# A change to a kernel

A Trainium2 kernel in raw Bass. Each change is traced through the code before it is run; then its result is given, and at the end why.

## The inputs

From the reference program:

~~~python
D_MODEL = 1024
BATCH = 1
SEQ = 128
DEPTH = 2
DEC_BATCH = 1
DEC_SEQ = 512
PAST_LEN = 128
GRID_W = 64
NORM_EPS = 1e-6
D_FF = 4 * D_MODEL
N_EVEN = (DEPTH + 1) // 2
N_ODD = DEPTH // 2
HEAD_DIM = 64
A_HEADS = 8
A_KV_HEADS = 2
A_WIDTH = A_HEADS * HEAD_DIM
A_KV_WIDTH = A_KV_HEADS * HEAD_DIM
Q_BLOCK = 128
ROPE_THETA = 10000.0
ATTN_SCALE = HEAD_DIM ** -0.5
B_HEADS = 8
B_DK = 64
B_DV = 64
B_FDIM = B_HEADS * B_DK
B_VDIM = B_HEADS * B_DV
B_CHUNK = 64
AB_SIZES = (A_WIDTH, A_KV_WIDTH, A_KV_WIDTH, B_FDIM, B_FDIM, B_FDIM, B_VDIM, B_VDIM)
AB_IN = A_WIDTH + 2 * A_KV_WIDTH + 3 * B_FDIM + 2 * B_VDIM
AB_OUT = A_WIDTH + B_VDIM
C_N = 64
C_HEADS = D_MODEL // C_N
DECAY_LORA = 64
AAA_LORA = 64
GATE_LORA = 128
LN_X_EPS = 64e-5
kernel_name = 'hybrid_dit_gqa_hgrn2_rwkv7_step'
~~~

The reference program's inputs, by name, type and shape:

~~~text
x_prompt: float32 [1, 128, 1024]
x_sample: float32 [1, 512, 1024]
cache_attn_k: float32 [1, 1, 128, 2, 64]
cache_attn_v: float32 [1, 1, 128, 2, 64]
state_hgrn_fwd: float32 [1, 1, 8, 64, 64]
state_hgrn_bwd: float32 [1, 1, 8, 64, 64]
state_rwkv_fwd: float32 [1, 1, 16, 64, 64]
state_rwkv_bwd: float32 [1, 1, 16, 64, 64]
c: float32 [1, 1024]
c_ctx: float32 [1024]
ada_w: float32 [2, 1024, 6144]
ada_b: float32 [2, 6144]
norm1_w: float32 [2, 1024]
norm2_w: float32 [2, 1024]
ab_w_in: float32 [1, 1024, 3328]
ab_w_out: float32 [1, 1024, 1024]
attn_q_norm: float32 [1, 64]
attn_k_norm: float32 [1, 64]
hgrn_lb: float32 [2, 512]
hgrn_g_norm: float32 [1, 64]
rwkv_mix: float32 [1, 6, 1024]
rwkv_wr: float32 [1, 1024, 1024]
rwkv_wk: float32 [1, 1024, 1024]
rwkv_wv: float32 [1, 1024, 1024]
rwkv_wo: float32 [1, 1024, 1024]
rwkv_w0: float32 [1, 2, 1024]
rwkv_w1: float32 [1, 2, 1024, 64]
rwkv_w2: float32 [1, 2, 64, 1024]
rwkv_a0: float32 [1, 2, 1024]
rwkv_a1: float32 [1, 2, 1024, 64]
rwkv_a2: float32 [1, 2, 64, 1024]
rwkv_g1: float32 [1, 1024, 128]
rwkv_g2: float32 [1, 128, 1024]
rwkv_k_k: float32 [1, 1024]
rwkv_k_a: float32 [1, 1024]
rwkv_r_k: float32 [1, 16, 64]
rwkv_ln_w: float32 [1, 1024]
rwkv_ln_b: float32 [1, 1024]
mlp_w1: float32 [2, 1024, 4096]
mlp_w2: float32 [2, 4096, 1024]
~~~

## The kernel

This version passes the check below. Parts that the changes do not touch are left out, as marked.

~~~python
from contextlib import ExitStack
import numpy as np
import concourse.bass as bass
from concourse import mybir
F32 = mybir.dt.float32
F32R = mybir.dt.float32r
ALU = mybir.AluOpType
ACT = mybir.ActivationFunctionType
AXX = mybir.AxisListType.X
P = 128
D = 1024
KT = D // P
NS, NP_ = 512, 128
T = NS + NP_
# ... lines 15 to 63 left out
U_X, U_H = 0, 8
# ... lines 65 to 67 left out
U_R, U_RK, U_RV, U_MID, U_XI = 16, 24, 32, 40, 43
RING = 65 * T
SLOT = 4096
ARENA = RING + 2 * SLOT
# ... lines 72 to 84 left out
def program(nc, a, o):
    with ExitStack() as ctx:
# ... lines 87 to 103 left out
        def S(name):
            if name not in sems:
                sems[name] = ctx.enter_context(nc.semaphore(name))
            return sems[name]
        def unit(u, n=1):
            return AR[:, u * T:(u + n) * T] if n == 1 else AR[:, u * T:(u + n) * T].rearrange("p (u t) -> p u t", u=n)
        def flat(off, n):
            return AR[:, off:off + n]
# ... lines 112 to 136 left out
        V, A, G = nc.vector, nc.scalar, nc.gpsimd
# ... lines 138 to 195 left out
        def load_blocks(sp, name, after=lambda i: None, skip=0):
            for i, (w, kt, n, _) in enumerate(stages[name]):
                if i < skip:
                    continue
                b = first_block[name] + i
                if b >= ADA_FIRST:
                    sp.wait_ge(S("tile_product"), tiles_upto[b - 3 if b < ADA_FIRST + 2 else b - 1])
                dst = slot(b, kt, n)
                if w in ("lora_w1", "lora_a1"):
                    src = a["rwkv_w1" if w == "lora_w1" else "rwkv_a1"][0]
                    parts = [(dst[:, :, 64 * d:64 * d + 64], src[d].rearrange("(k p) n -> p k n", p=P)) for d in range(2)]
                else:
                    parts = [(dst, w)]
                for x, y in parts:
                    sp.dma_start(x, y).then_inc(loaded(b), 16)
                after(i)
# ... lines 212 to 221 left out
        def products(pe, name, act, each=None, after=lambda n: None):
            n = first_tile[name]
            for i, (_, kt, cn, tiles) in enumerate(stages[name]):
# ... lines 225 to 227 left out
                for kind, j, _x in tiles:
                    pb = 2 * (n % 2)
                    if n - first_tile[name] >= 2:
                        pe.wait_ge(S("tile_evacuated"), n - 1)
# ... lines 232 to 253 left out
                    last.then_inc(S("tile_product"), 1)
# ... lines 255 to 321 left out
                act.wait_ge(S("tile_product"), fast_n[f - 2][0] + 1)
# ... lines 323 to 348 left out
            last.then_inc(S("tile_product"), 1)
# ... lines 350 to 356 left out
            act.wait_ge(S("tile_product"), (first_tile["ada1"] + LATE.index((l, b)) if late(l, b) else first_tile["ada0"] + b) + 1)
# ... lines 358 to 373 left out
        def ada_dve(dve, step, l, b0, b1):
# ... lines 375 to 386 left out
            V.memset(SML[:, 20:21], 0.0).then_inc(S("tile_evacuated"), b1 - b0)
        norms = [0]
        NORM_AT = [(24, 25, 26), (U_S, U_S + 1, U_S + 5), (16, 17, 18), (U_S, U_S + 1, U_S + 5)]
        def norm_square(act, i, k, ready, count, first_half=None):
# ... lines 391 to 394 left out
            if first_half:
                c0, after = first_half
                A.activation(to[:, c0:T], x[:, c0:T], ACT.Square)
                act.wait_ge(S(ready), after)
# ... lines 399 to 523 left out
        def mlp_sp(sp, l):
            for n, (grp, kind, b) in enumerate(BLOCKS):
                g = NBLK * l + n
                if n >= 2:
# ... lines 528 to 530 left out
                    else:
                        sp.wait_ge(S("slot_low"), 28 * group_n(l, before) + max(x for x, (d, _j) in enumerate(PREPARED) if d == i) + 1)
# ... lines 533 to 639 left out
        def weight_sums(dve, l, grp, i, part):
            g, n = NBLK * l + 8 * grp + 4 + i, 3 * (4 * group_n(l, grp) + i)
            w = quarters(g)
            if n:
                dve.wait_ge(S("slot_low"), 28 * group_n(l, grp - (i == 0)) + SUMS_DONE[i - 1][part])
# ... lines 645 to 648 left out
            else:
                dve.wait_ge(S("weight_sums"), n + part)
                V.tensor_tensor(SUMS[:, 1 + part], SUMS[:, part], w[:, (0, 2)[part - 1]], ALU.add).then_inc(S("weight_sums"), 1)
# ... lines 652 to 666 left out
        def mlp_act(act, step, l):
# ... lines 668 to 679 left out
            def sums_high(grp, b, part):
                act.wait_ge(S("hidden_sums"), 2 * (4 * group_n(l, grp) + b) + part + 1)
# ... lines 682 to 712 left out
        def mlp_dve(dve, step, l):
# ... lines 714 to 716 left out
            def hidden(grp, b):
# ... lines 718 to 729 left out
                for part in range(2):
                    dve.wait_ge(S("hidden_high"), 4 * n + 3 + part)
                    o = slice(4 + 2 * part, 6 + 2 * part)
                    V.tensor_tensor(HBL[:, b, o, :], h[:, o, :], HBH[:, b, 3 + 2 * part:5 + 2 * part, :], ALU.subtract).then_inc(S("hidden_split"), 1)
# ... lines 734 to 807 left out
        def in_dve(dve, step):
# ... lines 809 to 813 left out
            f0 = fast_first["in"]
            fast_low(dve, f0)
            dve.wait_ge(S("in_split"), KT)
            dve.wait_ge(S("tile_product"), fast_n[f0][0])
# ... lines 818 to 821 left out
            for n in range(n0 + 11, n0 + 31):
# ... lines 823 to 829 left out
                if U_F <= x < U_F + 8:
                    dve.wait_ge(S("tile_evacuated"), n + 1)
                    p = (x - U_F) % 4
                    V.tensor_scalar(unit(x), unit(x), LB[:, 5, p:p + 1], LB[:, 4, p:p + 1], ALU.mult, ALU.add)
                elif i >= 23:
                    dve.wait_ge(S("gate_sigmoid"), i - 22)
                    V.tensor_tensor(in_halves(unit(x)), halves(2 * (n % 2)), in_halves(unit(U_S + n % 2)), ALU.mult).then_inc(S("tile_evacuated"), 1)
        def out_x(name, k):
            return unit((U_MIX if name == "out0" else U_R) + k)
        def residual_dve(dve, name, gate):
            ADA = ADAS[:, int(name[-1]), :, :]
            X = unit(U_X, 8)
            f0 = fast_first[name]
# ... lines 843 to 847 left out
            for n, _, (_, j, m) in tile_list(name):
                dve.wait_ge(S("tile_product"), n + 1)
# ... lines 850 to 853 left out
                ins.then_inc(S("tile_evacuated"), 1)
# ... lines 855 to 859 left out
        def out_splits_act(act, step, name):
            f0 = fast_first[name]
# ... lines 862 to 866 left out
            for k in range(KT):
                if k < 6:
                    fast_high(act, f0 + 2 + k)
                norm_square(act, i, k, "tile_evacuated", first_tile[name] + k + 1)
# ... lines 871 to 873 left out
        def evac_act(act, name, func, tm_dst, after=lambda n: None, gated=lambda x: False):
            first_gated = first_tile["in"] + 23
            for n, i, (kind, j, x) in tile_list(name):
                act.wait_ge(S("tile_product"), n + 1)
                pb = 2 * (n % 2)
                if gated(x) and kind == "cm":
                    if n - first_gated >= 2:
                        act.wait_ge(S("tile_evacuated"), n - 1)
# ... lines 882 to 887 left out
                elif kind == "cm":
# ... lines 889 to 892 left out
                ins.then_inc(S("tile_evacuated"), 1)
                if n + 2 in fast_of and fast_raw(fast_of[n + 2])[0] == name:
                    fast_high(act, fast_of[n + 2])
                after(n)
        VA = unit(U_VA).rearrange("p (t c) -> p t c", t=TT_)
        COS = flat((U_S + 4) * T, NS)
        SIN = flat((U_S + 4) * T + NS, NS)
        KD = flat((U_S + 4) * T + 2 * NS, 2 * 768).rearrange("p (k t) -> p k t", k=2)
        ROPED = flat((U_S + 4) * T + 2 * NS + 2 * 768, NS)
        CK = flat((U_S + 9) * T, 256).rearrange("p (a c) -> p a c", a=2)
        KOUT = flat((U_S + 9) * T + 256, 128)
# ... lines 904 to 906 left out
        def qk_act(act, step, n):
            i = n - first_tile["in"]
            if 10 <= i < 15:
                k = i - 10
                act.wait_ge(S("tile_evacuated"), n + 1)
# ... lines 912 to 924 left out
            if i == 17:
# ... lines 926 to 929 left out
                for kv in range(2):
                    r0 = 64 * kv
                    for half in range(2):
                        h = slice(64 * half, 64 * half + 64)
# ... lines 934 to 969 left out
        def qk_loads(sp):
            sp.wait_ge(S("norm_out"), KT)
            sp.dma_start(flat((U_S + 4) * T, 2 * NS), a["rope"]).then_inc(S("rope_loaded"), 16)
# ... lines 973 to 976 left out
        HALF = [slice(0, 64), slice(64, 128)]
# ... lines 978 to 981 left out
        def attn_pe(pe):
            def scores(m):
# ... lines 984 to 986 left out
                for c0, n, b in ((0, NS, 0), (NS, NP_, 1)) if t < 4 else ((T, NP_, 0),):
                    for h, r in enumerate(HALF):
# ... lines 989 to 999 left out
            def values(m):
# ... lines 1001 to 1005 left out
                vc = slice(64 * (hp // 2), 64 * (hp // 2) + 64)
                for j in range(kt):
                    v = VA[:, 4, vc] if t == 4 else (VA[:, j, vc] if j < 4 else CK[:, 1, vc])
                    for h, r in enumerate(HALF):
# ... lines 1010 to 1087 left out
        h0 = U_H * T
        HGM = flat(h0, 1024).rearrange("p (s d h c) -> p s d h c", s=2, d=2, h=2)
        HKT = flat(h0 + 1024, 512).rearrange("p (s d c) -> p s d c", s=2, d=2)
        HS = flat(h0 + 1536, 2 * 2 * 11 * 64).rearrange("p (s d x v) -> p s d x v", s=2, d=2, x=11)
        HS2 = flat(h0 + 1536 + 2816, 128).rearrange("p (d v) -> p d v", d=2)
        HDEC = flat(h0 + 1536 + 2944, 40).rearrange("p (s d c) -> p s d c", s=2, d=2)
# ... lines 1094 to 1101 left out
        def hgrn_pe(pe):
            def scores(m):
# ... lines 1104 to 1107 left out
                for d in range(2):
                    t = tile_of(i, d)
                    for h in range(2):
                        r = slice(64 * h, 64 * h + 64)
# ... lines 1112 to 1123 left out
            def increments(m):
# ... lines 1125 to 1130 left out
                for d in range(2):
                    t = tile_of(i, d)
                    for x in range(2):
                        c = x if d == 0 else 1 - x
                        cr = slice(64 * c, 64 * c + 64)
                        for h in range(2):
                            r = slice(64 * h, 64 * h + 64)
# ... lines 1138 to 1140 left out
            def outputs(m):
# ... lines 1142 to 1147 left out
                for d in range(2):
                    t = tile_of(i, d)
                    for h, r in enumerate(HALF):
                        mm(PS[r, 3, 128 * d:128 * d + 128], VB[:, t, 128 * p + 64 * h:128 * p + 64 * h + 64],
                           HGM[:, m % 2, d, h, :], start=d == 0, stop=False, shared=True)
                for d in range(2):
                    t = tile_of(i, d)
                    for x in range(2):
                        c = x if d == 0 else 1 - x
                        for h, r in enumerate(HALF):
# ... lines 1158 to 1170 left out
            for m in range(NH_):
# ... lines 1172 to 1180 left out
                elif m + 1 < NH_:
# ... lines 1182 to 1345 left out
        def hgrn_sp(sp):
            def load(p):
                if p >= 2:
                    sp.wait_ge(S("hgrn_out_psum"), 5 * (p - 1))
                for d, n in enumerate(("state_hgrn_fwd", "state_hgrn_bwd")):
# ... lines 1351 to 1358 left out
                    load(p + 2)
            load(0)
            load(1)
# ... lines 1362 to 1368 stand in the diff
                    span[0] += n
                    return span[0] - n
            raise AssertionError("the arena is full")
        def take(n):
            return flat(take_at(n), n)
        XI = [unit(U_XI, 8), unit(U_XI + 8, 8)]
        def blocks4(w=1):
            return take(256 * w).rearrange("p (d w h x) -> p d w h x", d=2, w=w, h=2)
        NSLOT = NCH + 2
        ard_at, bkd_at = take_at(2 * NSLOT * 128), take_at(2 * NSLOT * 128)
        ARD = [flat(ard_at + NSLOT * 128 * d, NSLOT * 128).rearrange("p (c x) -> p c x", c=NSLOT) for d in range(2)]
        BKD = [flat(bkd_at + NSLOT * 128 * d, NSLOT * 128).rearrange("p (c x) -> p c x", c=NSLOT) for d in range(2)]
        st_at = take_at(2 * 11 * 64)
        ST = [flat(st_at + 704 * d, 704).rearrange("p (c v) -> p c v", c=11) for d in range(2)]
        UV = [take(512).rearrange("p (s j v) -> p s j v", s=2, j=4) for _ in range(2)]
        XV = [take(256).rearrange("p (s h v) -> p s h v", s=2, h=2) for _ in range(2)]
        XS = take(128).rearrange("p (d v) -> p d v", d=2)
# ... lines 1386 to 1400 stand in the diff
        P1, P3, IQ, IQ8, NT, Y1, Y2 = (blocks4() for _ in range(7))
        KB = [take(1024).rearrange("p (h d w x) -> p h d w x", h=2, d=2, w=2) for _ in range(2)]
        BTs = [take(512).rearrange("p (h d w x) -> p h d w x", h=2, d=2, w=2) for _ in range(2)]
        R, K = unit(U_R, 8), unit(U_RK, 8)
        RV = unit(U_RV, 8).rearrange("p u t -> p (u t)").rearrange("p (t c) -> p t c", t=TT_)
        MID = unit(U_MID, 3)
        SQ2, RT2 = YS, YS
        MIXES = [(1, 0, 1), (4, 1, 2), (5, 2, 3), (3, 3, 5), (0, 5, 7), (2, 7, 9)]
        def stage_of_block(i):
            return next(s for s, (_, b0, b1) in enumerate(MIXES) if b0 <= i < b1)
        def proj_tiles_upto(s):
            return first_tile["proj"] + sum(len(b[3]) for b in stages["proj"][:MIXES[s][2]])
        def scale_act(act, s, k):
            mrow = MIXES[s][0]
            if k == 0:
                act.wait_ge(S("mix_weights"), 1)
                if s >= 2:
                    act.wait_ge(S("tile_product"), proj_tiles_upto(s - 2))
            act.wait_ge(S("norm_out"), 2 * KT + k + 1)
            A.activation(XI[s % 2][:, k, :], unit(U_H, 8)[:, k, :], ACT.Identity, scale=OMM[:, 8 * mrow + k:8 * mrow + k + 1])\
                .then_inc(S("mix_scaled"), 1)
        def proj_act(act, n):
            for s in range(4):
                if n + 1 == proj_tiles_upto(s):
                    for k in range(KT):
                        scale_act(act, s + 2, k)
        def mix_dve(dve, step, s, k):
            H, xi, c = unit(U_H, 8), XI[s % 2], R_MIX + 8 * MIXES[s][0] + k
            dve.wait_ge(S("mix_scaled"), KT * s + k + 1)
            for g, (t0, n) in enumerate(GROUPS):
# ... lines 1431 to 1433 left out
            ins.then_inc(S("mixed_input"), 1)
        def mix_split(dve, step, s, k):
            x, r = XI[s % 2][:, k, :], s - 4
            dve.wait_ge(S("mixed_input"), KT * s + k + 1)
# ... lines 1438 to 1444 stand in the diff
            f0 = fast_first["proj"]
            for k in range(KT):
                mix_dve(dve, step, 4, k)
                mix_split(dve, step, 4, k)
            fast_low(dve, f0)
            fast_low(dve, f0 + 1)
            for k in range(KT):
                mix_dve(dve, step, 5, k)
                mix_split(dve, step, 5, k)
                if k < 6:
# ... lines 1455 to 1460 stand in the diff
        B_PR = {k: i + 1 for i, k in enumerate(("KB", "D", "N", "XV", "Y1", "BT", "Y2", "Y3"))}
        A_VE = {k: i + 1 for i, k in enumerate(("QD", "QO", "IQ8", "P3"))}
        A_SC = {k: i + 1 for i, k in enumerate(("Q2", "Q4"))}
        A_PO = {k: i + 1 for i, k in enumerate(("P1", "IQ2", "IQ4"))}
        B_VE = {k: i + 1 for i, k in enumerate(("KB", "Y1", "Y2", "Y3"))}
        B_SC = {k: i + 1 for i, k in enumerate(("D", "N", "XV", "BT"))}
# ... lines 1467 to 1493 left out
        ACT_ORDER = ("k_sum", ("y1", -1), "decays2", ("B1", 1), ("A1", 2), "u0", "decays4", "prompt", "bonus", ("decays1", 1), "a", ("B2", 1),
                     "state", "w", ("A2", 2), ("k_square", 1), ("BT", 1), ("decays0", 1), "u1", ("decays3", 1), ("mean", 1), ("var", 1), "final")
        POOL_ORDER = (("A2", 1), ("x1", -1), ("G", 2), ("B0", 1), "x0", ("A1", 2))
        def run_iteration(n, order, tasks, side=None, aux={}):
            for entry in order:
# ... lines 1499 to 1503 left out
                if what in ASIDE:
                    i, q = ASIDE[what]
                    if m % 5 == i and 0 <= m // 5 + q < 8:
                        side((what, m // 5 + q))
                elif what in aux:
# ... lines 1509 to 1511 left out
                elif what[0] in "xusy":
# ... lines 1513 to 1519 left out
        FIRST_ASIDE = [(x, 0) for x in ("prompt", "w", "a", "k_sum")]
        LORA = ("prompt", "w", "a")
        LAST_ASIDE = [(x, 7) for x in ("final", "mean", "var", "gate")]
        def evacuated(eng, item):
            kind, q = item
            sem, val = {"GR": ("b_vector", 4 * q + B_VE["KB"]), "BT": ("b_scalar", 4 * q + B_SC["BT"]), "final": ("rwkv_final", q + 1), "mean": ("rwkv_centred", q + 1),
                        "var": ("rwkv_y_rs", q + 1), "gate": ("rwkv_pair_done", q + 1), "prompt": ("rwkv_sig", 3 * q + 1),
                        "w": ("rwkv_sig", 3 * q + 2), "a": ("rwkv_sig", 3 * q + 3),
# ... lines 1528 to 1530 left out
        def rwkv_pe(pe):
# ... lines 1532 to 1535 left out
            def head_sums(rhs):
                for b, (t0, n) in enumerate(GROUPS):
                    for h, r in enumerate(HALF):
                        ins = mm(PS[r, 6 + b, 0:n], CON[r, C_BD64 + 64 * h:C_BD64 + 64 * h + 64], rhs[r, t0:t0 + n])
                return ins
            def lora(w, c0, t0, n):
                for d, r in enumerate(HALF):
                    for h in range(2):
                        ins = mm(PS[HALF[h], 6 + d, c0:c0 + n], LW[r, w, 64 * h:64 * h + 64], MID[r, w, t0:t0 + n])
                return ins
            def side(item):
                kind, q = item
                if before[0]:
                    evacuated(pe, before[0])
                before[0] = item
                if kind in LORA:
                    pe.wait_ge(S("rwkv_weights"), 64 * (q + 1))
                    if kind == "prompt":
                        lora(0, 0, NS, NP_)
                        lora(1, NP_, NS, NP_).then_inc(S("rwkv_lora"), 1)
                    else:
                        lora("wa".index(kind), 0, 0, NS).then_inc(S("rwkv_lora"), 1)
                elif kind == "k_sum":
                    pe.wait_ge(S("rwkv_k_square"), q + 1)
                    head_sums(SQ).then_inc(S("rwkv_k_sum"), 1)
                elif kind == "state":
                    for d in range(2):
                        for h, r in enumerate(HALF):
                            ins = mm(PS[r, 6, 64 * d:64 * d + 64], STL[r, d, :], CON[r, 64 * h:64 * h + 64])
                    ins.then_inc(S("rwkv_state_psum"), 1)
                elif kind == "final":
                    pe.wait_ge(S("rwkv_state"), 2 * (5 * q + 5))
                    for d in range(2):
                        for h, r in enumerate(HALF):
                            ins = mm(PS[r, 6, 64 * d:64 * d + 64], ST[d][r, 10, :], CON[r, 64 * h:64 * h + 64])
                    ins.then_inc(S("rwkv_final_psum"), 1)
                elif kind == "mean":
                    pe.wait_ge(S("rwkv_ysum"), q + 1)
                    head_sums(YS).then_inc(S("rwkv_mean"), 1)
                elif kind == "var":
                    pe.wait_ge(S("rwkv_yc_square"), q + 1)
                    head_sums(SQ2).then_inc(S("rwkv_var"), 1)
                elif kind == "gate":
                    pe.wait_ge(S("rwkv_gate_weights"), 16 * (q + 1))
                    wide(G2[:, q % 2, :], MID[:, 2, :]).then_inc(S("rwkv_gate"), 1)
                elif kind == "bonus":
                    pe.wait_ge(S("rwkv_bonus_raw"), q + 1)
                    head_sums(BN[q % 2]).then_inc(S("rwkv_bonus_psum"), 1)
                elif kind == "values":
                    for t in range(TT_):
                        ins = nc.tensor.transpose(pair(6)[:, 128 * t:128 * t + 128], RV[:, t, 128 * q:128 * q + 128], ident)
                    ins.then_inc(S("rwkv_values_psum"), 1)
# ... lines 1588 to 1606 left out
            def units_of(m):
                for hh, d, h in ALL8:
                    yield hh, d, h, place(m // 5, chunk(m % 5, d, hh))
# ... lines 1610 to 1673 left out
            def each_dh(n, s):
                for d in range(2):
                    hh = s if d == 0 else 1 - s
                    for h in range(2):
                        yield d, h, hh, chunk(n % 5, d, hh)
# ... lines 1679 to 1701 left out
            def walk_s(n, s):
# ... lines 1703 to 1705 left out
                    mm(PS[HALF[h], 4 + d, 192 + 64 * hh:256 + 64 * hh], UV[n % 2][:, s, 2 * d + h, :], KB[n % 2][:, h, d, hh, 64:128],
                       start=False, stop=True, shared=True)
                for d, h, hh, c in each_dh(n, s):
# ... lines 1709 to 1716 stand in the diff
            for n in range(-4, NB + 2):
# ... lines 1718 to 1723 stand in the diff
                if tables[0] != "log and exp":
                    log_exp_tables()
                tables[0] = "log and exp"
            def side(item):
                kind, q = item
                if kind in LORA:
                    tables[0] = "sigmoid"
                    if q:
                        act.wait_ge(S("rwkv_bonus_raw"), q)
                        act.wait_ge(S("rwkv_staged"), 5 * q)
                    act.wait_ge(S("rwkv_lora"), 3 * q + LORA.index(kind) + 1)
                    for w in range(2) if kind == "prompt" else ("wa".index(kind),):
                        for d in range(2):
                            col = (R_W0, R_A0)[w] + 8 * d + q
                            bias = PC[:, 1, col:col + 1]
                            if kind == "prompt":
                                ins = A.activation((SW, AD)[w][d][:, NS:T], PS[:, 6 + d, NP_ * w:NP_ * w + NP_], ACT.Sigmoid, bias=bias)
                            else:
                                ins = A.activation((SW, AD)[w][d][:, 0:NS], PS[:, 6 + d, :], ACT.Sigmoid, bias=bias)
                    ins.then_inc(S("rwkv_sig"), 1)
                elif kind == "k_sum":
                    log_exp()
                    act.wait_ge(S("rwkv_k_max"), q + 1)
                    step(A.activation(RT, RT, ACT.Ln, scale=64.0 * LN_LIFT))
                    A.activation(RT, RT, ACT.Exp, scale=-0.5, bias=EPSC[:, 2:3]).then_inc(S("rwkv_k_rs"), 1)
                elif kind == "state":
                    act.wait_ge(S("rwkv_state_psum"), q + 1)
                    for d in range(2):
                        ins = A.activation(ST[d][:, 7 * d, :], PS[:, 6, 64 * d:64 * d + 64], ACT.Copy)
                    ins.then_inc(S("rwkv_state_in"), 1)
                elif kind == "final":
                    act.wait_ge(S("rwkv_final_psum"), q + 1)
                    if q:
                        act.wait_ge(S("rwkv_final_out"), 64 * q)
                    A.activation(STO, PS[:, 6, 0:128], ACT.Copy).then_inc(S("rwkv_final"), 1)
                elif kind == "mean":
                    act.wait_ge(S("rwkv_centred"), q + 1)
                    A.activation(SQ2, K[:, q, :], ACT.Square).then_inc(S("rwkv_yc_square"), 1)
                elif kind == "bonus":
                    act.wait_ge(S("rwkv_bonus_psum"), q + 1)
                    A.activation(BN[q % 2], pair(6), ACT.Copy, scale=64.0).then_inc(S("rwkv_bonus"), 1)
                elif kind == "var":
                    log_exp()
                    act.wait_ge(S("rwkv_var"), q + 1)
                    step(A.activation(RT2, pair(6), ACT.Ln, bias=EPSC[:, 1:2]))
                    A.activation(RT2, RT2, ACT.Exp, scale=-0.5).then_inc(S("rwkv_y_rs"), 1)
            def k_square(q):
                if q:
                    act.wait_ge(S("rwkv_staged"), 5 * q)
                A.activation(SQ, K[:, q, :], ACT.Square, scale=PC[:, 1, R_KK + q:R_KK + q + 1]).then_inc(S("rwkv_k_square"), 1)
            def decays(q, i):
# ... lines 1775 to 1777 left out
                elif i == 4 and q >= 2:
                    act.wait_ge(S("rwkv_s_psum"), 2 * 5 * (q - 1))
                log_exp()
                if i == 0:
                    ends = BCS[:, 63:63 + 2 * (T - 63)].rearrange("p (d y) -> p d y", d=2)[:, :, 0:T - 63:64]
                    A.activation(PE_[:, q % 2], ends, ACT.Exp, scale=-DECAY)
                A.activation(slots2(ard_at, q, i, 64, 64), tiles2(BCS, i), ACT.Exp, scale=-DECAY)
                step(A.activation(slots2(ard_at, q, i, 0, 0), tiles2(SWS, i), ACT.Exp, scale=-DECAY))
                A.activation(tiles2(BCS, i), tiles2(BCS, i), ACT.Exp, scale=DECAY).then_inc(S("rwkv_decays"), 1)
# ... lines 1787 to 1807 left out
            def walk_u(n, s):
                k = 2 * n + s
                act.wait_ge(S("rwkv_u_psum"), k + 1)
                for z, r in enumerate(HALF):
                    ins = A.activation(UV[n % 2][r, s, 2 * z:2 * z + 2, :], PS[r, 4:6, 64:128], ACT.Copy)
                ins.then_inc(S("rwkv_u"), 1)
            def walk_y(n, s):
                act.wait_ge(S("rwkv_state"), 2 * n + 2)
                if n >= 5:
                    act.wait_ge(S("rwkv_ysum"), n // 5)
# ... lines 1818 to 1826 stand in the diff
            aux = {"k_square": (0, 1, k_square), "decays0": (2, 1, decays, 0), "decays1": (3, 1, decays, 1),
                   "decays2": (3, 1, decays, 2), "decays3": (4, 1, decays, 3), "decays4": (4, 1, decays, 4)}
            for n in range(-4, NB + 2):
# ... lines 1830 to 1835 stand in the diff
            def pcol(row, q):
                return PC[:, 1, row + q:row + q + 1]
            def cum(q, d):
                dve.wait_ge(S("rwkv_sig"), 3 * q + 2)
                m = CON[:, C_SCAN:C_SCAN + T] if d == 0 else CON[:, C_SCAN + T:C_SCAN:-1]
                x, y = (SW[d], BC[d]) if d == 0 else (SW[d][:, ::-1], BC[d][:, ::-1])
                step(V.tensor_tensor_scan(y, m, x, 0.0, ALU.mult, ALU.add))
                V.tensor_tensor(SW[d], BC[d], SW[d], ALU.subtract).then_inc(S("rwkv_cum"), 1)
            def k_max(q):
                dve.wait_ge(S("rwkv_k_sum"), q + 1)
                V.tensor_scalar(RT, pair(6), 1e-24 / 64, None, ALU.max).then_inc(S("rwkv_k_max"), 1)
            def keys(q, part):
                if part == 0:
                    step(V.tensor_scalar(oka, pcol(R_KA, q), -1.0, 1.0, ALU.mult, ALU.add))
                    dve.wait_ge(S("rwkv_k_rs"), q + 1)
                    if q:
                        dve.wait_ge(S("rwkv_staged"), 5 * q)
                    step(V.scalar_tensor_tensor(KKN, K[:, q, :], pcol(R_KK, q), RT, ALU.mult, ALU.mult))
                elif part == 1:
                    dve.wait_ge(S("rwkv_sig"), 3 * q + 3)
                    for d in range(2):
                        V.scalar_tensor_tensor((SQ, RT)[d], KKN, -1.0, AD[d], ALU.mult, ALU.mult)
                elif part == 2:
                    for d in range(2):
                        step(V.tensor_scalar(AD[d], AD[d], pcol(R_KA, q), oka, ALU.mult, ALU.add))
                else:
                    for d in range(2):
                        step(V.tensor_tensor(AD[d], AD[d], K[:, q, :], ALU.mult))
            def staging(q, i):
# ... lines 1865 to 1867 left out
                V.tensor_tensor(aa, aa, tiles2(KKN, i), ALU.mult)
                V.tensor_tensor(slots2(bkd_at, q, i, 0, 64), tiles2(KKA, i), tiles2(BCS, i), ALU.mult)
                V.tensor_tensor(slots2(bkd_at, q, i, 64, 0), tiles2(ADS, i), tiles2(BCS, i), ALU.mult).then_inc(S("rwkv_staged"), 1)
# ... lines 1871 to 1914 left out
            def side(item):
                kind, q = item
                if kind == "k_sum":
                    k_max(q)
                elif kind == "mean":
                    dve.wait_ge(S("rwkv_mean"), q + 1)
                    V.tensor_tensor(K[:, q, :], YS, pair(6), ALU.subtract).then_inc(S("rwkv_centred"), 1)
                elif kind == "gate":
                    dve.wait_ge(S("rwkv_gate"), q + 1)
                    V.tensor_tensor(R[:, q, :], K[:, q, :], pair(6), ALU.mult).then_inc(S("rwkv_pair_done"), 1)
                elif kind == "values":
                    dve.wait_ge(S("rwkv_bonus"), q + 1)
                    dve.wait_ge(S("rwkv_values_psum"), q + 1)
                    V.tensor_tensor(BN[q % 2], BN[q % 2], pair(6), ALU.mult).then_inc(S("rwkv_bonus_v"), 1)
# ... lines 1929 to 1932 left out
            def y_norm(q, part):
                YC = K[:, q, :]
                if part == 0:
# ... lines 1936 to 1940 left out
                    dve.wait_ge(S("rwkv_bonus_v"), q + 1)
                    step(V.tensor_tensor(YC, YC, BN[q % 2], ALU.add))
            def bonus_raw(q):
# ... lines 1944 to 1954 stand in the diff
            aux = {"cum0": (0, 1, cum, 0), "cum1": (1, 1, cum, 1), "keys0": (1, 1, keys, 0),
                   "keys1": (1, 1, keys, 1), "keys2": (1, 1, keys, 2), "keys3": (2, 1, keys, 3), "bonus_raw": (3, 1, bonus_raw),
                   "staging0": (2, 1, staging, 0), "staging1": (3, 1, staging, 1), "staging2": (3, 1, staging, 2),
                   "staging3": (4, 1, staging, 3), "staging4": (4, 1, staging, 4),
                   "y_sum": (0, -1, y_sum), "y_norm0": (2, -1, y_norm, 0), "y_norm1": (2, -1, y_norm, 1)}
            for n in range(-4, NB + 2):
                run_iteration(n, DVE_ORDER, tasks, side, aux)
            y_sum(7)
            side(("mean", 7))
# ... lines 1964 to 1969 stand in the diff
            i64 = con(C_I64, 64).unsqueeze(1).unsqueeze(1).broadcast_to([P, 2, 2, 64])
            def s2(n, s):
# ... lines 1972 to 1976 left out
                at = pe_at + 20 * ((n // 5) % 2) + cs[0]
# ... lines 1978 to 1980 left out
            def start(m):
                pool.wait_ge(S("a_vector"), 4 * m + A_VE["QD"])
                for d, r in enumerate(HALF):
# ... lines 1984 to 1998 left out
            def values(m):
# ... lines 2000 to 2002 left out
                for z in range(2):
                    for part in range(2):
                        d = 1 - z
                        ins = G.tensor_copy(UV[m % 2][HALF[z], step_of(d, part), 2 * d:2 * d + 2, :],
                                            RV[HALF[part], tile_of(i, d), 128 * q:128 * q + 128].rearrange("p (h v) -> p h v", h=2))
                        if (z, part) != (1, 1):
# ... lines 2009 to 2014 left out
            pool.wait_ge(S("rwkv_prompt_zero"), 1)
            tasks = dict(G=start, A1=squares, A2=fourths, B0=values)
# ... lines 2017 to 2034 stand in the diff
                    for d in range(2):
                        for h in range(2):
                            r = slice(64 * h, 64 * h + 64)
                            sp.dma_start(o["rwkv"][d][0, 0, 2 * p + h], STO[r, 64 * d:64 * d + 64]).then_inc(S("rwkv_final_out"), 16)
# ... lines 2039 to 2046 left out
        XROWS = flat(16 * T, TT_ * D).rearrange("p (t d) -> p t d", t=TT_)
        PROWS = flat(U_S * T, 3 * 128).rearrange("p (w c) -> p w c", w=3)
# ... lines 2049 to 2073 left out
        def setup_pe(pe):
# ... lines 2075 to 2086 left out
            for w, n in enumerate((P, R1, R2)):
# ... lines 2088 to 2105 left out
        def setup_dve(dve, step):
# ... lines 2107 to 2110 left out
            for w, n in enumerate((P, R1, R2)):
# ... lines 2112 to 2153 left out
        def _(sp):
            load_input(sp)
            load_rows(sp)
            load_blocks(sp, "ada0")
            load_blocks(sp, "in", lambda i: qk_loads(sp) if i == 1 else None)
# ... lines 2159 to 2161 left out
            sp.wait_ge(S("kv_stored"), 32)
            sp.wait_ge(S("stage_done"), 4 * 2)
            hgrn_sp(sp)
# ... lines 2165 to 2171 stand in the diff
            load_blocks(sp, "out1", skip=1)
            sp.wait_ge(S("rwkv_final_out"), 8 * 64)
            mlp_sp(sp, 1)
            out_sp(sp)
        def act_h(i, k):
            return unit(U_H + k)
        @block.tensor
        def _(pe):
# ... lines 2180 to 2182 left out
            products(pe, "in", act_h, each=lambda i, k: pe.wait_ge(S("norm_out"), k + 1), after=lambda n: qk_pe(pe, n))
# ... lines 2184 to 2188 left out
            products(pe, "out0", lambda i, k: unit(U_MIX + k))
            norm_pe(pe, 1)
            stage_end(pe, "pe")
# ... lines 2192 to 2201 stand in the diff
            stage_end(pe, "pe")
            mlp_pe(pe, 1)
            stage_end(pe, "pe")
            out_pe(pe)
        @block.vector
        def _(dve):
# ... lines 2208 to 2222 left out
            stage_end(dve, "dve")
            norm_dve(dve, 1)
            mlp_dve(dve, step, 0)
# ... lines 2226 to 2234 stand in the diff
            norm_dve(dve, 3)
            mlp_dve(dve, step, 1)
            stage_end(dve, "dve")
        @block.scalar
        def _(act):
# ... lines 2240 to 2259 left out
            mlp_act(act, step, 0)
            stage_end(act, "act")
            norm_act(act, step, 2, 0)
# ... lines 2263 to 2273 stand in the diff
            norm_act(act, step, 3, 1)
            mlp_act(act, step, 1)
            stage_end(act, "act")
# ... lines 2277 to 2297 left out
_IN = ["x_prompt", "x_sample", "cache_attn_k", "cache_attn_v", "state_hgrn_fwd", "state_hgrn_bwd", "state_rwkv_fwd",
       "state_rwkv_bwd", "c", "c_ctx", "ada_w", "ada_b", "norm1_w", "norm2_w", "ab_w_in", "ab_w_out", "attn_q_norm",
       "attn_k_norm", "hgrn_lb", "hgrn_g_norm", "rwkv_mix", "rwkv_wr", "rwkv_wk", "rwkv_wv", "rwkv_wo", "rwkv_w0",
       "rwkv_w1", "rwkv_w2", "rwkv_a0", "rwkv_a1", "rwkv_a2", "rwkv_g1", "rwkv_g2", "rwkv_k_k", "rwkv_k_a", "rwkv_r_k",
# ... lines 2302 to 2305 left out
def kernel(**inputs):
# ... lines 2307 to 2315 left out
    o = {"y_prompt": outs["y_prompt"], "y_sample": outs["y_sample"], "k": outs["new_attn_k"], "v": outs["new_attn_v"],
         "hgrn": (outs["new_hgrn_fwd"], outs["new_hgrn_bwd"]), "rwkv": (outs["new_rwkv_fwd"], outs["new_rwkv_bwd"])}
# ... lines 2318 to 2320 left out
~~~

## The check

Each version is built for the chip and then run in the instruction-level simulator with its race detector on. The run must end, and the outputs must be finite and agree with the reference within bounds. A version can fail by a data race, a semaphore race, a deadlock, NaN or inf, wrong values, a read of memory that it has not written, or a refusal by the build. The simulator fills memory that was never written with NaN and refuses most reads of bytes that still belong to an earlier tile. The race detector takes semaphore waits and drains, with what follows from them, as order. Queue order serves between TensorE's matmuls and transposes, except in the row-tile case below; on another engine it does not order a compute instruction's write after an earlier compute instruction's read, whatever the distance. It also counts as data races, when nothing orders them, two engines on one PSUM bank and 32-partition quadrant, reads included; two matmuls from different row tiles of one tiling mode into one bank and quadrant; and two Pool instructions in which different Q7 cores both read or both write the same 16 partitions, the cores being counted from each operand's start partition. A wait on an engine's compute instruction covers its earlier compute instructions. Most reads of SBUF or PSUM bytes last written under another tensor's name are refused, padding included.

## Change 1, to the kernel above

~~~diff
--- before.py
+++ after.py
@@ -1362,7 +1362,8 @@
             load_blocks(sp, "ada1", lambda i: final({9: 0, 14: 1, 18: 2}[i]) if i in (9, 14, 18) else None)
             load_blocks(sp, "out0")
             final(3)
-        spans = [[U_H * T, (U_H + 8) * T], [(U_MID + 3) * T, ARENA]]
+        AHEAD = 59 * T + 2736
+        spans = [[U_H * T, (U_H + 8) * T], [(U_XI + 8) * T, AHEAD], [AHEAD + 1088, ARENA]]
         def take_at(n):
             for span in spans:
                 if span[1] - span[0] >= n:
@@ -1386,15 +1387,15 @@
         S2 = take(128).rearrange("p (d v) -> p d v", d=2)
         YD = [take(T) for _ in range(2)]
         BN = [take(T) for _ in range(2)]
-        SWS, BCS, ADS, KKA = take(2 * T), take(2 * T), take(2 * T), take(2 * T)
+        SWS, BCS, ADS, KKA = (flat((U_XI + 2 * x) * T, 2 * T) for x in range(4))
         SW, BC, AD = ([x[:, 0:T], x[:, T:2 * T]] for x in (SWS, BCS, ADS))
-        KKN, (SQ, RT) = take(T), (KKA[:, 0:T], KKA[:, T:2 * T])
+        KKN, (SQ, RT) = flat(AHEAD, T), (KKA[:, 0:T], KKA[:, T:2 * T])
         YS = take(T)
-        STL = take(128).rearrange("p (d k) -> p d k", d=2)
+        STL = flat(AHEAD + T, 128).rearrange("p (d k) -> p d k", d=2)
         STO = take(128)
-        LW = take(256).rearrange("p (w c) -> p w c", w=2)
+        LW = flat(AHEAD + T + 128, 256).rearrange("p (w c) -> p w c", w=2)
         G2 = take(256).rearrange("p (s c) -> p s c", s=2)
-        pe_at = take_at(64)
+        pe_at = AHEAD + T + 384
         PE_ = flat(pe_at, 40).rearrange("p (s d c) -> p s d c", s=2, d=2)
         QD, A1, A2, DD = blocks4(2), blocks4(2), blocks4(3), blocks4(2)
         QO, TTs = ([blocks4(), blocks4()] for _ in range(2))
@@ -1438,7 +1439,19 @@
             step(V.tensor_copy(PROJ_T[:, 0, :], x))
             step(V.tensor_tensor(PROJ_L[r][:, k, :], x, PROJ_T[:, 0, :], ALU.subtract))
             V.tensor_copy(PROJ_H[r][:, k, :], x).then_inc(S("fast_x"), 1)
-        def proj_dve(dve, step):
+        KEY_TILE = proj_tiles_upto(4)
+        def proj_pe_after(side, n):
+            for i, item in enumerate(FIRST_ASIDE):
+                if n == KEY_TILE + 1 + i:
+                    side(item)
+        def proj_act_after(side, k_square, n):
+            if n == KEY_TILE:
+                A.wait_ge(S("tile_evacuated"), n + 1)
+                k_square(0)
+            for i, item in enumerate(FIRST_ASIDE):
+                if n == KEY_TILE + 1 + i:
+                    side(item)
+        def proj_dve(dve, step, cum, k_max, keys):
             for s in range(1, 4):
                 for k in range(KT):
                     mix_dve(dve, step, s, k)
@@ -1455,6 +1468,13 @@
                     fast_low(dve, f0 + 2 + k)
             for f in range(f0 + 8, f0 + 16):
                 fast_low(dve, f)
+                if f == f0 + 12:
+                    cum(0, 0)
+                    cum(0, 1)
+                elif f == f0 + 14:
+                    k_max(0)
+            for part in range(4):
+                keys(0, part)
         NB = 40
         UNITS = [(d, h) for d in range(2) for h in range(2)]
         A_PR = {k: i + 1 for i, k in enumerate(("Q", "Q2", "Q4", "P3"))}
@@ -1709,8 +1729,7 @@
                     ins = mm(PS[HALF[h], 4 + d, 128:192], BTs[n % 2][:, h, d, hh, :], UV[n % 2][:, s, 2 * d + h, :],
                              start=False, stop=True, shared=True)
                 ins.then_inc(S("rwkv_s_psum"), 1)
-            for item in FIRST_ASIDE:
-                side(item)
+            yield side
             tasks = dict(G=gram, A1=squares, A2=fourths, A3=eighths, B1=diagonal, B2=off_diagonal, GR=read_keys,
                          B3=first_block, BT=turn_keys, B4=second_block, B5=third_block)
             tasks.update(x=walk_x, u=walk_u, s=walk_s)
@@ -1718,6 +1737,7 @@
                 run_iteration(n, PE_ORDER, tasks, side)
             for item in LAST_ASIDE:
                 side(item)
+            yield
         def rwkv_act(act, step):
             tables = [None]
             def log_exp():
@@ -1818,9 +1838,7 @@
                 for d in range(2):
                     t = tile_of(n % 5, d)
                     A.activation(YD[d][:, 128 * t:128 * t + 128], PS[:, 4 + d, 192:320], ACT.Copy).then_inc(S("rwkv_y"), 1)
-            k_square(0)
-            for item in FIRST_ASIDE:
-                side(item)
+            yield side, k_square
             decays(0, 0)
             tasks = dict(A1=squares, A2=fourths, B1=diagonal, B2=off_diagonal, BT=turn_keys)
             tasks.update(dict(u=walk_u, y=walk_y))
@@ -1830,6 +1848,7 @@
                 run_iteration(n, ACT_ORDER, tasks, side, aux)
             for item in LAST_ASIDE:
                 side(item)
+            yield
         def rwkv_dve(dve, step):
             i64 = con(C_I64, 64).unsqueeze(1).unsqueeze(1).broadcast_to([P, 2, 2, 64])
             oka = SML[:, 16:17]
@@ -1944,11 +1963,7 @@
                 step(V.tensor_tensor(BN[q % 2], AD[0], AD[1], ALU.add))
                 V.scalar_tensor_tensor(BN[q % 2], BN[q % 2], pcol(R_RK, q), R[:, q, :], ALU.mult, ALU.mult)\
                     .then_inc(S("rwkv_bonus_raw"), 1)
-            cum(0, 0)
-            cum(0, 1)
-            k_max(0)
-            for part in range(4):
-                keys(0, part)
+            yield cum, k_max, keys
             staging(0, 0)
             tasks = dict(G=gram, GR=read_keys, B3=lambda m: block(m, "Y1", Y1), B4=lambda m: block(m, "Y2", Y2), B5=third_block, A3=eighths)
             tasks.update(dict(x=walk_x, s=walk_s))
@@ -1964,6 +1979,7 @@
             y_norm(7, 0)
             y_norm(7, 1)
             side(("gate", 7))
+            yield
         def rwkv_pool(pool, step):
             def units(x):
                 return con(C_I64, 64)[x].unsqueeze(1).broadcast_to([x.stop - x.start, 2, 64])
@@ -2017,18 +2033,21 @@
             tasks.update(dict(x=s2))
             for n in range(-4, NB + 2):
                 run_iteration(n, POOL_ORDER, tasks)
+        def rwkv_weights(sp, q):
+            c = slice(128 * q, 128 * q + 128)
+            if q:
+                sp.wait_ge(S("rwkv_sig"), 3 * q)
+                sp.wait_ge(S("rwkv_state_psum"), q)
+            for w, n in enumerate(("rwkv_w2", "rwkv_a2")):
+                sp.dma_start(LW[:, w, :], a[n][0, :, :, c].rearrange("d k n -> (d k) n")).then_inc(S("rwkv_weights"), 16)
+            for d, n in enumerate(("state_rwkv_fwd", "state_rwkv_bwd")):
+                sp.dma_start(STL[:, d, :], a[n][0, 0, 2 * q:2 * q + 2].rearrange("h v k -> (h v) k"))\
+                    .then_inc(S("rwkv_weights"), 16)
         def rwkv_sp(sp):
             for q in range(10):
                 c = slice(128 * q, 128 * q + 128)
-                if q < 8:
-                    if q:
-                        sp.wait_ge(S("rwkv_sig"), 3 * q)
-                        sp.wait_ge(S("rwkv_state_psum"), q)
-                    for w, n in enumerate(("rwkv_w2", "rwkv_a2")):
-                        sp.dma_start(LW[:, w, :], a[n][0, :, :, c].rearrange("d k n -> (d k) n")).then_inc(S("rwkv_weights"), 16)
-                    for d, n in enumerate(("state_rwkv_fwd", "state_rwkv_bwd")):
-                        sp.dma_start(STL[:, d, :], a[n][0, 0, 2 * q:2 * q + 2].rearrange("h v k -> (h v) k"))\
-                            .then_inc(S("rwkv_weights"), 16)
+                if 0 < q < 8:
+                    rwkv_weights(sp, q)
                 if q >= 2:
                     p = q - 2
                     sp.wait_ge(S("rwkv_final"), p + 1)
@@ -2165,7 +2184,7 @@
             sp.wait_ge(S("stage_done"), 4 * 4)
             mlp_sp(sp, 0)
             sp.wait_ge(S("stage_done"), 4 * 6)
-            load_blocks(sp, "proj")
+            load_blocks(sp, "proj", lambda i: rwkv_weights(sp, 0) if i == 6 else None)
             sp.wait_ge(S("stage_done"), 4 * 7)
             rwkv_sp(sp)
             sp.wait_ge(S("stage_done"), 4 * 8)
@@ -2192,10 +2211,13 @@
             mlp_pe(pe, 0)
             norm_pe(pe, 2)
             stage_end(pe, "pe")
+            rwkv = rwkv_pe(pe)
+            rwkv_side = next(rwkv)
             products(pe, "proj", lambda i, k: XI[stage_of_block(i) % 2][:, k, :],
-                     each=lambda i, k: pe.wait_ge(S("mixed_input"), KT * stage_of_block(i) + k + 1))
+                     each=lambda i, k: pe.wait_ge(S("mixed_input"), KT * stage_of_block(i) + k + 1),
+                     after=lambda n: proj_pe_after(rwkv_side, n))
             stage_end(pe, "pe")
-            rwkv_pe(pe)
+            next(rwkv)
             stage_end(pe, "pe")
             products(pe, "out1", lambda i, k: unit(U_R + k))
             norm_pe(pe, 3)
@@ -2226,9 +2248,10 @@
             stage_end(dve, "dve")
             V.tensor_scalar(OMM, PC[:, 1, R_MIX:R_MIX + 48], -1.0, 1.0, ALU.mult, ALU.add).then_inc(S("mix_weights"), 1)
             norm_dve(dve, 2)
-            proj_dve(dve, step)
+            rwkv = rwkv_dve(dve, step)
+            proj_dve(dve, step, *next(rwkv))
             stage_end(dve, "dve")
-            rwkv_dve(dve, step)
+            next(rwkv)
             stage_end(dve, "dve")
             residual_dve(dve, "out1", 16)
             stage_end(dve, "dve")
@@ -2263,11 +2286,13 @@
             scale_act(act, 0, KT - 1)
             for k in range(KT):
                 scale_act(act, 1, k)
+            rwkv = rwkv_act(act, step)
+            rwkv_side, rwkv_square = next(rwkv)
             evac_act(act, "proj", lambda u: {U_MID: ACT.Tanh, U_MID + 2: ACT.Sigmoid}.get(u, ACT.Copy),
                      lambda kind, j, t: (RV[:, t, 512 * j:512 * j + 512], 512),
-                     lambda n: proj_act(act, n))
+                     lambda n: (proj_act(act, n), proj_act_after(rwkv_side, rwkv_square, n)))
             stage_end(act, "act")
-            rwkv_act(act, step)
+            next(rwkv)
             stage_end(act, "act")
             out_splits_act(act, step, "out1")
             stage_end(act, "act")
~~~

### Trace

**Step 1. Hunks in order.**
- Allocator: `spans` becomes three; `AHEAD = 59 * T + 2736`. SWS, BCS, ADS, KKA move to units U_XI..U_XI+7; KKN, STL, LW, pe_at move to AHEAD.
- `proj_pe_after`, `proj_act_after`: side tasks follow tiles KEY_TILE to KEY_TILE+4.
- `proj_dve`: cum after fast_low f0+12, k_max after f0+14, keys at the end.
- rwkv_pe, rwkv_act, rwkv_dve become generators; their preludes go.
- `rwkv_weights` for q=0 moves behind proj block 6; rwkv_sp calls it from q=1.
- Main blocks: `next(rwkv)` before proj, and again after stage_end.

**Step 2. Does the arena still hold every take?** T=640. Spans are 5120, 51T to 59T+2736 = 7856, and from 65T-16 to ARENA = 8208 words. First fit, with NCH=10, so NSLOT=12:
- ard 3072 goes to s1 (2048 left). bkd 3072 goes to s2 (4784). st 1408 goes to s1 (640).
- UV 512 goes to s1 (128), UV 512 to s2 (4272). XV 2x256 leaves 3760. XS 128 fills s1.
- S2 leaves 3632, YD 2352, BN 1072, YS 432, STO 304, G2 48.
- QD 512, A1 512, A2 768, DD 512 leave s3 at 5904. QO and TTs take 1024 (4880), seven blocks take 1792 (3088), KB 2048 (1040), BTs 1024 (16).

Everything fits, with 48 and 16 words over. `raise AssertionError("the arena is full")` is not reached. At AHEAD, 640+128+256+64 = 1088 equals the hole exactly; PE_ needs 40 of its 64.

**Step 3. Does an early out1 load meet a moved buffer?** `load_blocks(sp, "out1", skip=1)` implies that block 0 is loaded earlier, in lines left out. Under the old layout QD began at 65T-64, now at 65T-16. Relative to RING, IQ8 began at 4032 and now begins at 4080; it crosses 4096 in both. Slot 0 therefore overlaps QD to IQ8 and slot 1 overlaps IQ8 to BTs, before and after. The set of owners does not change.

**Step 4. Who still reads XI[0] when the sides write it?** Stages 0, 2, 4 use XI[0] (units 43-50); stage 5 uses XI[1] (51-58). KEY_TILE is the first stage 5 tile. Activation has waited `tile_product` to KEY_TILE+1 before `k_square(0)` writes SQ (unit 49), so the stage 4 matmuls have finished. Scales for stage 5 go to XI[1], and `proj_act` stops at s+2=5. SW and AD are written later still. BC is written by DVE after `rwkv_sig` 2, which lies behind those Activation waits. The places of PROJ_H and PROJ_L are left out. The printed split reads x after writing PROJ_L, so PROJ_L[1] of a slice is not its XI[1] slice; whether it avoids XI[0] is not shown.

**Step 5. K tile 0.** K[:,0,:] comes from this same engine's evacuation. The Trainium skill's page on the PSUM and the page on VectorE ask for a semaphore for a same-engine read after write. `A.wait_ge(S("tile_evacuated"), n + 1)` at n=KEY_TILE supplies it: the evacuation of tile n raises the count to n+1. DVE later reads K behind `rwkv_k_rs`, incremented by a later Activation instruction.

Correction: it is the VectorE page, with its ScalarE accumulator case, that carries this warning; the PSUM page says nothing of it. The wait is what closes the place.

**Step 6. Lora inputs.** LW and STL: SP has waited stage_done 24, then loads four pieces of 16 each, 64 in total, and PE waits `rwkv_weights` 64. At q=1 SP waits `rwkv_sig` 3 and `rwkv_state_psum` 1, so LW and STL are not overwritten early. MID was formerly ordered by stage_end. Now PE, before tile KEY_TILE+1, waits `tile_evacuated` n-1 = KEY_TILE, which covers the MID tiles of stages 0 to 2.

**Step 7. PSUM.** Products use pb = 0 or 2, pairs 0-1 and 2-3. The sides use banks 6 and 7. lora puts row tile d in bank 6+d, so no two row tiles share a bank. head_sums puts each row half in its own partition half, and follows the wait for `rwkv_sig` 3 through `evacuated`. No bank is shared with products.

**Step 8. Can the four queues block each other?** Taking f0+8+j as the weights of tile KEY_TILE+j (16 fast tiles over stages 4 and 5):
- After KEY+1 PE does prompt; Activation evacuates KEY+1, issues fast_high for KEY+3, then does prompt, sig 1.
- After KEY+2 PE waits sig 1 and does w; Activation issues high f0+12, then sig 2.
- DVE issues low f0+12, then cum waits sig 2. Reaching sig 2 needs tiles to KEY+2 only, whose lows are done.
- After KEY+3, a gives sig 3.
- After KEY+4, whose low f0+12 is done, PE does k_sum. Activation issues high f0+14 first, then waits `rwkv_k_max`.
- DVE issues low 13 and low 14, which need tile KEY+4 and high f0+14, both behind it; then k_max waits k_sum, already issued. Activation goes on and makes k_rs.
- PE at KEY+6 needs tile_evacuated KEY+5, that is tiles to KEY+4, already counted.
- keys(0) waits k_rs and sig 3, both met without any later DVE instruction.

SP's q=0 load has no wait of its own, so blocks 7 and 8 follow. No cycle appears. The bodies of fast_low and fast_high are partly left out.

**Step 9. SQ and RT reuse.** k_max writes RT (unit 50) after `rwkv_k_sum`. keys part 1 writes SQ after PE's read, ordered by that same wait, and RT after Activation's Exp through k_rs and after DVE's own `step`.

**Step 10. Generators.** Each has a second `yield`, so the second next() returns. Closures keep `before`, `tables`, `oka`. `before[0]` is k_sum when the main loop starts, as formerly. Statements ahead of the first yield now run before proj; the printed ones are definitions and views. The `rwkv_prompt_zero` increment lies in left-out lines. The pool function, which waits on it, is unchanged, but the writer is unseen. Table state: after k_sum only Copy activations follow in proj, and the ScalarE page says copy is in every set; `decays` calls log_exp anyway.

**Step 11. KKN, STL and LW bytes at AHEAD.** They start 2736 words above 59T, and the hole ends 16 below RING. 2736 = 2048+640+48 matches two fast weight tiles, PROJ_T and the 48 columns of OMM, but their definitions are left out. On the printed lines nothing in proj touches AHEAD.

**Step 12. Weighing.** No printed line gives a fault. The riskiest new access is `k_square(0)` writing SQ over XI[0] while stage 5 runs; Activation's wait on `tile_product` KEY_TILE+1 closes it. The remaining risk lies in hidden aliases (PROJ_L, the 2736 words) and in statements before the yields. The forecast is a pass.

Verdict before the run: it passes the check (chance of passing: 82 in 100).

### Result

The version passed the check. It also gave the right result on a Trainium2 chip.

## Why change 1 passed

A near version failed with a data race:

~~~text
RaceCondition: Single-core race (core 0)
READ(arena_49) without proper synchronization with prior op WRITE(arena_49) which is Activation instruction #722, but this READ is only synchronized with Activation instructions through #719.
Prior Instruction I-28106 : ACT Activation wait:S[tile_product]>=85 out=[dt.float32@arena_49_set+15360:[[49792, 128], [1, 640]]] in=[dt.float32@psum_set:[[4096, 128], [512, 2], [1, 320]], 0, 1, 0] func=ActivationFunctionType.Copy  update:S[tile_evacuated]++1
[cut]
~~~

From that version to this one:

~~~diff
--- before.py
+++ after.py
@@ -1447,4 +1447,5 @@
         def proj_act_after(side, k_square, n):
             if n == KEY_TILE:
+                A.wait_ge(S("tile_evacuated"), n + 1)
                 k_square(0)
             for i, item in enumerate(FIRST_ASIDE):
~~~

The easiest place to break is tile `KEY_TILE`. Activation copies that tile from PSUM into the first unit of K, and soon after `k_square(0)` reads `K[:, q, :]` on the same engine. The old kernel read it only after proj had ended and `stage_end(act, "act")` had run. The change moves the read into proj, and `A.wait_ge(S("tile_evacuated"), n + 1)` now guards it.

The near version lacks only that line. Its message names the write: a Copy that waits `tile_product` 85, so n = 84, from PSUM pair 0 to `arena_49_set+15360`. Since 15360 = 24 * 640, that is unit `U_RK`, K for q = 0. The copy is Activation #722 and the read is ordered only through #719. The message does not print the reader; likely it is the Square of `k_square(0)`. The copy raises `tile_evacuated` to 85, exactly what the added wait asks for.

The deciding rule, that queue order on Activation does not order a read after an earlier write, comes from the check, which takes semaphore waits and drains as order; the near run applies it. The VectorE page measured a like case for a ScalarE accumulator output used as a scale.

The trace in hindsight. The forecast was right. Step 5 decided it: it named the same-engine read of K and the wait that closes it, and the near run bears this out. Step 12 named the write of SQ over XI[0] as the riskiest new access; the near run shows that the read of K by the same `k_square(0)` was the place that breaks. Step 5 also says "The Trainium skill's page on the PSUM and the page on VectorE ask for a semaphore"; it corrects this itself, since of these two only the VectorE page gives the warning. The recount of steps 2 and 3 agrees: 48 and 16 words over, QD formerly at 65T-64, IQ8 at 4032 and now 4080. Steps 4, 8, 10 and 11 rested partly on left-out lines, and step 11's split of 2736 was a guess. The pass settles for the simulator that the PROJ buffers, the bytes at AHEAD and the fast_low and fast_high waits raise no fault; it does not confirm that split.

To carry over. When work is moved from behind a stage barrier to just after the instruction that produces its input, check for a semaphore wait on that producer even if both run on Activation.
